# A change to a kernel

A Trainium2 kernel in raw Bass. Each change is traced through the code before it is run; then its result is given, and at the end why.

## The inputs

From the reference program:

~~~python
D_MODEL = 2048
BATCH = 1
SEQ = 512
DEPTH = 1
DEC_BATCH = 8
DEC_SEQ = 4
PAST_LEN = 1024
PAGE_SIZE = 128
N_HEADS = 8
N_KV_HEADS = 2
GQA = N_HEADS // N_KV_HEADS
HEAD_DIM = 128
ATTN_W = N_HEADS * HEAD_DIM
KV_W = N_KV_HEADS * HEAD_DIM
GATE_COLS = 3 * N_HEADS
BLOCK_CMP = 32
STRIDE_CMP = 16
CMP_HID = 256
SEL_BLOCK = 64
TOP_N = 16
WINDOW = 512
Q_BLOCK = 128
CONV_CH = D_MODEL - ATTN_W
CONV_W = 31
IN_COLS = ATTN_W + 6 * KV_W + GATE_COLS + 2 * CONV_CH
D_FF = 5632
FFN_CONV_W = 3
N_MEM = 256
MEM_HEADS = 4
MEM_HEAD_DIM = 128
MEM_W = MEM_HEADS * MEM_HEAD_DIM
ATTN_SCALE = HEAD_DIM ** -0.5
MEM_SCALE = MEM_HEAD_DIM ** -0.5
EPS = 1e-6
kernel_name = 'hymba_nsa_conformer_step'
~~~

The reference program's inputs, by name, type and shape:

~~~text
x_prompt: float32 [1, 512, 2048]
x_sample: float32 [8, 4, 2048]
cache_k_cmp: float32 [1, 80, 128, 2, 128]
cache_v_cmp: float32 [1, 80, 128, 2, 128]
cache_k_sel: float32 [1, 80, 128, 2, 128]
cache_v_sel: float32 [1, 80, 128, 2, 128]
cache_k_win: float32 [1, 8, 512, 2, 128]
cache_v_win: float32 [1, 8, 512, 2, 128]
state_conv: float32 [1, 8, 30, 1024]
state_ffn_conv: float32 [1, 8, 2, 5632]
cache_mem_k: float32 [1, 8, 256, 4, 128]
cache_mem_v: float32 [1, 8, 256, 4, 128]
page_table: int32 [8, 8]
mem_prompt: float32 [1, 256, 2048]
norm_mix_g: float32 [1, 2048]
w_in: float32 [1, 2048, 4632]
b_gate: float32 [1, 24]
cmp_k_pe: float32 [1, 32, 128]
cmp_k_w1: float32 [1, 4096, 256]
cmp_k_b1: float32 [1, 256]
cmp_k_w2: float32 [1, 256, 128]
cmp_v_pe: float32 [1, 32, 128]
cmp_v_w1: float32 [1, 4096, 256]
cmp_v_b1: float32 [1, 256]
cmp_v_w2: float32 [1, 256, 128]
conv_w: float32 [1, 31, 1024]
conv_b: float32 [1, 1024]
conv_ln_g: float32 [1, 1024]
conv_ln_b: float32 [1, 1024]
grp_norm_attn_g: float32 [1, 1024]
grp_norm_conv_g: float32 [1, 1024]
w_out: float32 [1, 2048, 2048]
norm_mem_g: float32 [1, 2048]
mem_norm_g: float32 [1, 2048]
w_mq: float32 [1, 2048, 512]
w_mk: float32 [1, 2048, 512]
w_mv: float32 [1, 2048, 512]
w_mo: float32 [1, 512, 2048]
norm_ffn_g: float32 [1, 2048]
w_ffn_gate: float32 [1, 2048, 5632]
w_ffn_up: float32 [1, 2048, 5632]
ffn_conv_w: float32 [1, 3, 5632]
ffn_conv_b: float32 [1, 5632]
w_ffn_down: float32 [1, 5632, 2048]
norm_final_g: float32 [2048]
~~~

## The kernel

This version passes the check below. Parts that the changes do not touch are left out, as marked.

~~~python
from contextlib import ExitStack
import numpy as np
import concourse.bass as bass
from concourse import mybir
F32 = mybir.dt.float32
I32 = mybir.dt.int32
ALU = mybir.AluOpType
ACT = mybir.ActivationFunctionType
AX_X = mybir.AxisListType.X
ds = bass.ds
P = 128
D = 2048
KT = D // P
SEQ = 512
NB, NT = 8, 4
SAMP = NB * NT
TOK = SEQ + SAMP
HALF = TOK // 2
QB = SEQ // P
HEADS, KV, GQA, DH = 8, 2, 4, 128
ATT = HEADS * DH
KVW = KV * DH
GATES = 3 * HEADS
CCH = D - ATT
CT = CCH // P
# ... lines 26 to 47 left out
T_Q, T_KC, T_VC, T_KS, T_VS, T_KW, T_VW = 0, 8, 10, 12, 14, 16, 18
N_QKV = 20
# ... lines 50 to 52 left out
PRODUCTS = 7
# ... lines 54 to 72 left out
    at, cols = {}, 0
    for n, a in parts.items():
        at[n] = (cols, cols + a.shape[1])
# ... lines 76 to 91 left out
def hybrid_step(nc, A, O):
    _, CONST_AT, _ = constants()
    NCONST = max(b for _, b in CONST_AT.values())
    with ExitStack() as ctx:
# ... lines 96 to 99 left out
        XR = sb("xT_region_b", [P, 2 * KT * TOK + 32])
        XT = XR[:, 0:KT * TOK].rearrange("p (a b) -> p a b", a=KT)
        RB = XR[:, KT * TOK + 32:]
        SPILL = nc.dram_tensor("residual_spill", (P, KT * TOK), F32, kind="Internal").ap()
        RC = sb("region_c", [P, N_QKV * TOK])
        RF = sb("region_f", [P, KT * TOK])
        RING = sb("weight_ring", [P, 4, 2048])
        VT = sb("v_tok", [P, 5, 4, DH])
        CST = sb("consts", [P, NCONST])
        ONES = sb("ones", [P, P])
# ... lines 110 to 116 left out
        SG = sb("scratch", [P, TOK])
# ... lines 118 to 123 left out
        PS = ctx.enter_context(nc.psum_tensor("ps", [P, 8, 512], F32))
        def cst(name, rows=P):
            a, b = CONST_AT[name]
            return CST[0:rows, a:b]
# ... lines 128 to 133 left out
        def flat(t, off, *shape, rows=P):
            n = int(np.prod(shape))
            v = t[0:rows, off:off + n]
            names = "abcd"[:len(shape)]
            if len(shape) == 1:
                return v
            return v.rearrange(f"p ({' '.join(names)}) -> p {' '.join(names)}", **dict(zip(names, shape)))
        def ring(k, *shape):
            return flat(RING[:, :, :].rearrange("p a b -> p (a b)"), k, *shape)
        def halves(ap):
            return ap.rearrange("p (h t) -> p h t", h=2)
        HTL = flat(RB, 0, KT, TOK)
        C = flat(RC, 0, N_QKV, TOK)
        MIX = flat(RF, 0, KT, TOK)
# ... lines 148 to 198 left out
        s_tr = sem("transposed")
# ... lines 200 to 202 left out
        s_rt = sem("root_ready")
# ... lines 204 to 225 left out
        jobs, total = {}, 0
# ... lines 227 to 233 left out
        def end_of(name):
            names = list(jobs)
            k = names.index(name)
            return jobs[names[k + 1]] if k + 1 < len(names) else total
# ... lines 238 to 243 left out
        OUT_PAIRS = KT // 2
# ... lines 245 to 295 left out
        def bank(k):
            return PS[:, 6 + k % 2, :]
# ... lines 298 to 330 left out
        def ucap_job(k):
            which, m = divmod(k - jobs["ucap"], 2)
# ... lines 333 to 373 left out
        s_pv = sem("values_summed")
# ... lines 375 to 382 left out
        s_xb = sem("residual_back")
# ... lines 384 to 387 left out
        VTF = VT[:, :, :, :].rearrange("p a b c -> p (a b c)")
        QA = flat(RB, 0, KV, P)
        QP = flat(RB, 256, KV, NB, 32)
        PSS = flat(RB, 768, KV, 1056)
        PSW = flat(RB, 2880, KV, 544)
        PSC = flat(RB, 3968, KV, 2, NC_S)
        PCT = flat(RB, 4220, KV, P)
        IMP = flat(RB, 4476, KV, N_SEL)
# ... lines 396 to 412 stand in the diff
        def key_chunk(c):
            if c < 8:
                return c // 4, c % 2, c % 4 // 2
            return (c - 8) // 2, c % 2, None
        def key_at(c, s=0):
            return jobs["s_ka"] + 4 * c + s if c < 4 else jobs["s_kb"] + 4 * (c - 4) + s
        def key_rows(c, s, a):
            which, kv, h = key_chunk(c)
            if h is None:
# ... lines 422 to 424 left out
        def pages(eng, name, slots, which, h, seqs, landed):
            for s in seqs:
                for k in range(4 * h, 4 * h + 4):
                    at = (4 * which + s) * PAGES + k
                    page = eng.value_load(PTB[0:1, at:at + 1], min_val=0, max_val=79)
                    eng.dma_start(slots[which][s][:, k * KVW:(k + 1) * KVW],
                                  A[name][0, ds(page, 1)].rearrange("o t k d -> (o t) (k d)")).then_inc(landed, 16)
        def window_rows(eng, name, slots, which, seqs):
            for s in seqs:
                eng.dma_start(slots[which][s], A[name][0, 4 * which + s].rearrange("(p t) k d -> p t (k d)", t=4)).then_inc(s_swn[which], 16)
        s_q = sem("sample_q_placed")
        s_s1 = sem("sample_first_scores")
        s_kt = sem("sample_keys_used")
# ... lines 438 to 441 left out
        s_so = sem("sample_values_summed")
        SQS = EX[:, 1, 0:CT * SAMP].rearrange("p (a t) -> p a t", a=CT)
        s_gsq = sem("attention_squares_ready")
        s_gad = sem("attention_squares_added")
        s_gss = sem("attention_squares_summed")
# ... lines 447 to 489 left out
        FFN_FIRST = (3, 4, 5, 1, 6, 2, 7)
        s_mrt = sem("memory_root")
        s_smx = sem("sample_neg_max")
        s_kmr = [sem(f"memory_key_rows{k}") for k in range(2)]
        s_vmr = [sem(f"memory_value_rows{k}") for k in range(2)]
        AT = flat(RC, 0, 8, TOK)
        ATS = [flat(RC, 4352 + 1088 * s, 4, HALF) for s in range(3)]
        GX = [flat(RC, 7616 + 562 * s, 2 + SEQ + NB * 6) for s in range(2)]
        FC = [flat(RC, 8740 + TOK * s, TOK) for s in range(2)]
        GSV = flat(RC, 9828, FT, 18)
# ... lines 500 to 506 stand in the diff
        MX, NM, SUM, FAC = stat(3, 12), stat(3, 12), stat(3, 12), stat(3, 12)
# ... lines 508 to 513 left out
        FR = flat(RF, 0, FF, rows=20)
# ... lines 515 to 520 left out
        s_prod = sem("ffn_products")
        s_wsum = sem("weight_sums")
        s_tsum = sem("token_sums")
        s_osum = sem("mix_token_sums")
# ... lines 525 to 542 left out
        def mem_job(k):
# ... lines 544 to 557 left out
            quarter = k - jobs["mvo"]
            src = bass.AP(PS, 512 * (6 + k % 2) + 16 * quarter, [[8 * 512, P], [P, MH], [SAMP + NT, 4], [1, NT]])
            return [(QM[:, :, SEQ + 16 * quarter:SEQ + 16 * quarter + 16].rearrange("p h (b t) -> p h b t", b=4), src)]
        def s_job(k):
            if jobs["s_cmp"] <= k < end_of("s_cmp"):
                kv, gated = divmod(k - jobs["s_cmp"], 2)
                dst = PCG[0:NC_S, kv, :] if gated else PCT[0:NC_S, kv, :]
# ... lines 565 to 571 stand in the diff
                         bank(k)[:, b % 4 * 32 + b // 4 * 16:][:, 0:16].rearrange("p (g t) -> p g t", g=GQA))
                        for b in range(4 * quarter, 4 * quarter + 4)]
            m = k - jobs["s_p"]
# ... lines 575 to 600 left out
        def wsum(ws, k, m):
            return ws[k].rearrange("p (m c) -> p m c", c=P)[:, 0:m, :]
# ... lines 603 to 611 left out
        def _(sp):
# ... lines 613 to 619 left out
            sp.dma_start(VECR[5:6, 0:ATT], A["grp_norm_attn_g"]).then_inc(s_vrow, 16)
            sp.dma_start(VECR[5:6, ATT:D], A["grp_norm_conv_g"]).then_inc(s_vrow, 16)
# ... lines 622 to 645 left out
            sp.dma_start(SPILL, XR[:, 0:KT * TOK]).then_inc(s_sp, 16)
# ... lines 647 to 678 left out
                    w1_slab(1, 1)
                    w1_slab(1, 3)
# ... lines 681 to 710 stand in the diff
                sp.dma_start(MR[tt], A["mem_prompt"][0, tt * P:(tt + 1) * P, :]).then_inc(s_mr, 16)
# ... lines 712 to 718 stand in the diff
                for j in range(4):
                    sp.wait_ge(s_used[j], SGR["mk"] + k)
# ... lines 721 to 749 left out
            for f0, n, gu, gd in ffn_plan:
                def load_gate_up(i, f0=f0, gu=gu):
                    for k in range(2):
                        for j in range(2):
# ... lines 754 to 756 left out
                            else:
                                sp.wait_ge(s_prod, i * (2 * PRODUCTS) + (PRODUCTS * (gu + k - 2) + (4, 7)[j]))
# ... lines 759 to 762 left out
                with sp.Fori(0, 4) as i:
                    for k in range(2):
                        for j in range(2):
                            sp.wait_ge(s_prod, i * (2 * PRODUCTS) + (PRODUCTS * (gd + k - 2) + (4, 7)[j]))
# ... lines 767 to 775 left out
        def _(pe):
# ... lines 777 to 801 left out
            def product(k, r, lhs, rhs):
                m = rhs.shape[1]
                for t in range(m):
                    mm = pe.matmul(prod(k, r), lhs[:, t, :], rhs[:, t, :], start=(t == 0), stop=(t == m - 1))
                mm.then_inc(s_prod, 1)
            def strassen(i, q, k, lo, hi, sums, ready, ws, clear=None, between=()):
# ... lines 808 to 817 left out
                pe.wait_ge(*ready[0])
# ... lines 819 to 825 left out
                    pe.wait_ge(s_part, i * 2 + q)
                pe.wait_ge(*ready[1])
# ... lines 828 to 833 stand in the diff
                pe.wait_ge(*ready[2])
                product(k, 2, wsum(ws, 1, m), sums[1])
                pe.wait_ge(s_wsum, i * 8 + (4 * q + 3))
                if k or again:
                    quad(2 if k else 5)
                pe.wait_ge(*ready[3])
# ... lines 840 to 847 stand in the diff
                product(k, 5, wsum(ws, 2, m), hi[:, :, HALF:TOK])
                if k:
                    quad(6)
                pe.wait_ge(*ready[5])
                if clear is not None:
                    turned(pe, clear)
                product(k, 6, w[:, 1, :, 1, :], sums[2])
# ... lines 855 to 906 left out
            def first_group():
                for j in range(4):
                    pe.wait_ge(s_slab[j], 16)
                    if j == 2:
                        pe.wait_ge(s_rt, 1)
# ... lines 912 to 1155 left out
            def values(u):
# ... lines 1157 to 1160 left out
                def product(m):
                    k = UJOB[u] + m
                    pe.wait_ge(s_te[k % 2], k // 2 + 1)
                    return pe.matmul(PS[:, 5, :], pieces[m][2], PT_[m][0:pieces[m][1], :], start=(m == 0), stop=(m == len(pieces) - 1))
# ... lines 1165 to 1173 left out
                product(len(pieces) - 1).then_inc(s_pv, 1)
# ... lines 1175 to 1181 left out
            def turn_keys(c):
                which, kv, h = key_chunk(c)
                if kv == 0:
# ... lines 1185 to 1193 stand in the diff
                    for a in range(4):
                        ins = turn(bank(k)[:, a * P:(a + 1) * P], key_rows(c, s, a))
                    ins.then_inc(s_tr, 1)
            def key_scores(c):
                which, kv, h = key_chunk(c)
                if c == 8:
                    pe.wait_ge(s_imr, 2)
# ... lines 1201 to 1207 stand in the diff
            pe.wait_ge(s_scr, 32)
            pe.wait_ge(s_ccr, 8)
# ... lines 1210 to 1229 left out
            for kv in range(KV):
                pe.matmul(PS[:, 4, 128 + kv * 32:128 + kv * 32 + N_SEL], PCT[0:NC_S, kv, :], cst("overlap", NC_S), start=True, stop=True).then_inc(s_im, 1)
# ... lines 1232 to 1234 left out
            for kv in range(KV):
                pe.matmul(PS[:, 5, 128 + kv * 32:128 + kv * 32 + N_SEL], cst("group"), IMP[:, kv, :], start=True, stop=True).then_inc(s_im, 1)
# ... lines 1237 to 1242 stand in the diff
                for kv in range(KV):
                    k = jobs["s_o"] + 2 * quarter + kv
                    tr_bank(k)
                    turn(bank(k)[:, 0:P], SOUT[:, quarter, kv, :]).then_inc(s_tr, 1)
            def strips(u, kv, probs, values, start=False, stop=False):
                for s in range(4):
                    mm = pe.matmul(PS[32 * s:32 * s + 32, 2 * u + kv, 0:DH], probs[:, 32 * s:32 * s + 32], values(s), start=start, stop=stop)
# ... lines 1250 to 1257 stand in the diff
                            mm = strips(u, kv, PTS[:, kv, a, :], lambda s: VSEL[u][s][:, at:at + DH])
                mm.then_inc(s_so, 1)
            def window_values(u):
                pe.wait_ge(s_swn[u], 128)
                for a in range(4):
                    for kv in range(KV):
                        mm = strips(u, kv, PTS[:, kv, 9 + a, :], lambda s: VWIN[u][s][:, a, kv * DH:(kv + 1) * DH], stop=(a == 3))
                mm.then_inc(s_so, 1)
            for kv in range(KV):
                pe.wait_ge(s_ss_, 2 + kv)
                for m in range(2):
                    k = jobs["s_p"] + 2 * kv + m
# ... lines 1270 to 1273 left out
            k = jobs["s_p"] + 4
            tr_bank(k)
            for kv in range(KV):
                ins = turn(bank(k)[0:SAMP, kv * P:(kv + 1) * P], PSS[:, kv, PAST:PAST + SAMP])
            ins.then_inc(s_tr, 1)
            for u in range(2):
                for kv in range(KV):
                    strips(u, kv, PCG[0:NC_S, kv, :], lambda s: VC[0:NC_S, (4 * u + s) * KV + kv, :], start=True)
            turned(pe, jobs["s_p"] + 5)
            for u in range(2):
# ... lines 1284 to 1289 stand in the diff
                tr_bank(k)
                for a in range(4):
                    ins = turn(bank(k)[:, a * P:(a + 1) * P], PSW[:, kv, a * P:(a + 1) * P])
                ins.then_inc(s_tr, 1)
            k = jobs["s_p"] + 7
            tr_bank(k)
# ... lines 1296 to 1311 stand in the diff
                for kt in range(CT):
                    mm = pe.matmul(PS[:, 5, 0:SAMP], ONES[:, :], SQS[:, kt, :], start=(kt == 0), stop=(kt == CT - 1))
                mm.then_inc(s_gss, 1)
            o_ready = [(s_h, HBASE["gattn"]), (s_h, HBASE["mem"]), (s_osum, 2), (s_osum, 3), (s_osum, 1), (s_osum, 4)]
            def out_pairs(i):
                for k in range(2):
                    between = (lambda: rows_turned(1), sample_squares_summed) if type(i) is int and k == 0 else ()
                    strassen(i, k, k, MIX[:, CT:KT, :], C[:, 0:CT, :], OTS, o_ready, OWS, between=between)
            steps(pe, 4, out_pairs, peel=True)
            pe.wait_ge(s_quad, PRODUCTS * OUT_PAIRS)
# ... lines 1322 to 1566 left out
        def _(act):
            def turned_tile(k, job):
                if k % 2 == 0:
                    act.wait_ge(s_tr, k + 1)
                    for dst, src in job(k):
                        ins = act.activation(dst, src, ACT.Copy)
                    ins.then_inc(s_te[0], 1)
# ... lines 1574 to 1648 left out
            for g in range(5):
                if 1 <= g <= 3:
                    for k in range(2):
# ... lines 1652 to 1661 left out
                        if g == 2 and k == 1:
                            for kt in range(CT):
                                act.wait_ge(s_yl, kt + 1)
                                act.activation(MIX[:, CT + kt, :], MIX[:, CT + kt, :], ACT.Silu, bias=CONVP[:, kt, 33:34]).then_inc(s_y, 1)
                        if g == 3 and k == 0:
                            squares("gconv", 3, lambda kt: MIX[:, CT + kt, :], lambda kt: act.wait_ge(s_y, kt + 1))
# ... lines 1668 to 1670 left out
                for j in range(4):
                    act.wait_ge(s_used[j], SGR["qkv"] + 1 + g)
                    act.activation(halves(C[:, 4 * g + j, :]), PAIR[j], ACT.Copy).then_inc(s_ps[j], 1)
# ... lines 1674 to 1693 left out
            for p_ in range(4):
# ... lines 1695 to 1702 left out
                for f in range(HT):
                    act.activation(HOD[f][:, 0:width], PS[:, 3 * f, 0:width], ACT.Copy).then_inc(s_my, 1)
# ... lines 1705 to 1720 left out
            for u in range(10):
                if u >= 2:
                    v = u - 2
                    if v:
                        act.wait_ge(s_pv, v)
# ... lines 1726 to 1728 left out
                    act.wait_ge(s_pv, v + 1)
                    act.activation(C[:, kv * GQA:(kv + 1) * GQA, qb * P:(qb + 1) * P],
                                   PS[:, 5, :].rearrange("p (g q) -> p g q", g=GQA), ACT.Copy).then_inc(s_ov, 1)
                if u < 8:
                    n = (UNITS[u][1] + 1) * P
                    act.wait_ge(s_nm, u + 1)
                    for h in range(GQA):
                        for br, (a, m) in enumerate(((0, n), (512, n), (1024, NC_P))):
                            v, c = PBUF[u % 3][:, h, a:a + m], 3 * h + br
# ... lines 1738 to 1745 stand in the diff
                    return
                if c == 0:
                    act.wait_ge(s_ov, 8)
                    act.wait_ge(s_rs, 3)
                if c >= 3:
                    act.wait_ge(s_gad, c - 2)
                act.activation(SQ[c % 2][:, 0:SEQ] if c else SG[:, 0:SEQ], C[:, c, 0:SEQ], ACT.Square).then_inc(s_gsq, 1)
# ... lines 1753 to 1757 left out
            act.wait_ge(s_smx, 1)
# ... lines 1759 to 1762 left out
            turned_tiles("s_cmp", s_job)
            for c in range(4, 9):
                keys_copied(c)
            act.wait_ge(s_smx, 2)
            exps(PSS[:, 0, :], 0, 2)
            keys_copied(9)
            act.wait_ge(s_smx, 3)
            exps(PSS[:, 1, :], 1, 2)
            keys_copied(10)
            keys_copied(11)
# ... lines 1773 to 1785 stand in the diff
            for k in range(jobs["s_o"] + 2, end_of("s_o")):
                turned_tile(k, s_job)
            turned(act, end_of("s_o"))
            act.wait_ge(s_gad, CT - 1)
            act.activation(SQS, C[:, 0:CT, SEQ:TOK], ACT.Square).then_inc(s_gsq, 1)
            act.wait_ge(s_gss, 2)
            act.activation(SG[:, SEQ:TOK], PS[:, 5, 0:SAMP], ACT.Sqrt, bias=cst("eps"), scale=1.0 / ATT).then_inc(s_grt, 1)
# ... lines 1793 to 1802 left out
            act.activation(MRT, MSQ, ACT.Sqrt, bias=cst("eps"), scale=1.0 / D).then_inc(s_mrt, 1)
# ... lines 1804 to 1815 left out
            for kind, dst in ((0, KMT), (1, VMT)):
                act.wait_ge(s_used[3], SGR["mk"] + kind + 1)
                act.activation(dst, PS[:, 2 * kind:2 * kind + 2, :], ACT.Copy).then_inc(s_mke, 1)
# ... lines 1819 to 1821 left out
            for q in (QMEM, QMEM + 1):
                act.wait_ge(s_qq, PRODUCTS * (q - 1) + 2)
                act.wait_ge(s_qp, PRODUCTS * q + 1)
                act.activation(QX, q_bank(q, 0), ACT.Copy).then_inc(s_qx, 1)
# ... lines 1826 to 1838 left out
            def mem_out(u):
                act.wait_ge(s_mpv, u + 1)
                act.activation(QM[:, :, u * P:(u + 1) * P], PS[:, 4, :].rearrange("p (h q) -> p h q", h=MH),
                               ACT.Copy).then_inc(s_mov, 1)
# ... lines 1843 to 1882 left out
            for f0, n, gu, gd in ffn_plan:
# ... lines 1884 to 1902 left out
                def final_square(t):
# ... lines 1904 to 1906 left out
                    act.activation(SQF[t % 2] if t else SG[:, :], XT[:, t, :], ACT.Square).then_inc(s_fsq, 1)
                ticks_at_last = FFN_TICKS - 32
                for i in range(4):
                    first_product(0, gd + 2 * i, 0)
                    for t in range(4 * i - 4, 4 * i) if i else ():
                        final_square(t)
                        act.wait_ge(s_fsq, t + 1)
                        act.activation(XT[:, t, :], XT[:, t, :], ACT.Copy, scale=VEC[:, t, 4:5]).then_inc(s_fg, 1)
# ... lines 1915 to 1923 left out
            act.activation(FRT[0:SAMP, 4:5], PS[0:SAMP, 5, 4:5], ACT.Sqrt, bias=cst("eps", SAMP), scale=1.0 / D).then_inc(s_frt, 1)
            act.activation(FRT[:, 0:4], PS[:, 5, 0:4], ACT.Sqrt, bias=cst("eps"), scale=1.0 / D).then_inc(s_frt, 1)
            act.wait_ge(s_frs, 2)
            turned(act, end_of("y"))
            for tt in range(5):
                n = P if tt < 4 else SAMP
                act.activation(YR[tt][0:n, 0:1024], YR[tt][0:n, 0:1024], ACT.Copy, scale=FRS[0:n, tt:tt + 1]).then_inc(s_ya, 1)
        @block.vector
        def _(dve):
            own = Chain(dve, s_dv)
            def turned_tile(k, job):
                if k % 2 == 1:
                    dve.wait_ge(s_tr, k + 1)
                    for dst, src in job(k):
                        ins = dve.tensor_copy(dst, src)
                    ins.then_inc(s_te[1], 1)
# ... lines 1940 to 1943 left out
            def inverse_root():
                roots[0] += 1
                dve.wait_ge(s_rt, roots[0])
                dve.reciprocal(RS[:, :], SG[:, :]).then_inc(s_rs, 1)
# ... lines 1948 to 1951 left out
            def weight_sums(i, q, k, m, ws):
# ... lines 1953 to 1958 left out
                if begun:
                    dve.wait_ge(s_prod, i * (2 * PRODUCTS) + (PRODUCTS * (q - 1) + (6 if type(i) is int and q == OUT_PAIRS + 1 else 5)))
                dve.tensor_tensor(s1, a21, a22, ALU.add).then_inc(s_wsum, 1)
                dve.wait_ge(s_wsum, i * 8 + (4 * q + 1))
                if type(i) is int and q == OUT_PAIRS:
                    dve.tensor_tensor(a21, a11, a21, ALU.subtract).then_inc(s_wsum, 1)
                    dve.tensor_tensor(s2, s1, a11, ALU.subtract).then_inc(s_wsum, 1)
                    dve.wait_ge(s_wsum, 4 * q + 3)
                else:
                    dve.tensor_tensor(s2, s1, a11, ALU.subtract).then_inc(s_wsum, 1)
                    dve.tensor_tensor(a21, a11, a21, ALU.subtract).then_inc(s_wsum, 1)
                    dve.wait_ge(s_wsum, i * 8 + (4 * q + 2))
                if begun:
# ... lines 1972 to 1978 stand in the diff
            def middle(i, q, k):
                done(i, q, 2)
                dve.tensor_tensor(U2, prod(k, 2), X1, ALU.add).then_inc(s_quad, 1)
                done(i, q, 3)
                sums(i, q, 2)
# ... lines 1984 to 2015 left out
            for kt in range(1, KT):
# ... lines 2017 to 2019 left out
                dve.tensor_tensor(SG[:, :], SG[:, :], SQ[kt % 2], ALU.add).then_inc(s_xad, 1)
# ... lines 2021 to 2038 left out
            def conv_tiles(i):
                loop = Chain(dve, s_cvl, i * STEPS)
                for t in range(2):
# ... lines 2042 to 2047 left out
                    if type(i) is int and t == 0:
                        dve.wait_ge(s_used[1], 1)
                        dve.tensor_tensor(halves(SG[:, :]), PAIR[1], halves(RS[:, :]), ALU.mult).then_inc(s_g0, 1)
# ... lines 2051 to 2083 left out
            b11, b12, b21, b22 = [HTL[:, 8 * j:8 * j + 8, h * HALF:(h + 1) * HALF] for j in range(2) for h in range(2)]
# ... lines 2085 to 2317 left out
            for u in range(10):
# ... lines 2319 to 2321 left out
                if u >= 2:
                    v = u - 2
                    if v:
                        dve.wait_ge(s_pv, v)
# ... lines 2326 to 2335 left out
            dve.wait_ge(s_pv, 8)
# ... lines 2337 to 2343 left out
            for kv in range(KV):
                diag = bass.AP(XR, KT * TOK + 32 + 256 + NB * 32 * kv, [[2 * KT * TOK + 32, P], [4 * 32 + 16, 2], [32, 4], [1, 16]])
                ins = dve.tensor_copy(diag, QA[:, kv, :].rearrange("p (s u r) -> p u s r", s=4, u=2))
                if kv == 0:
# ... lines 2348 to 2355 stand in the diff
                    dve.wait_ge(s_gsq, c + 1)
                    if c >= 2:
                        dve.wait_ge(s_gad, c - 1)
                    dve.tensor_tensor(SG[:, 0:SEQ], SG[:, 0:SEQ], SQ[c % 2][:, 0:SEQ], ALU.add).then_inc(s_gad, 1)
            keys_copied(0)
            zeros = cst("mask")[:, 4:4 + NC_S]
# ... lines 2362 to 2369 left out
            dve.tensor_scalar(SNM[:, 0:2], SMC, -SCALE, None, ALU.mult).then_inc(s_smx, 1)
# ... lines 2371 to 2402 left out
            def page_largest(kv):
# ... lines 2404 to 2410 left out
                dve.tensor_scalar(SNM[:, 2 + kv:3 + kv], SNM[:, 2 + kv:3 + kv], -SCALE, None, ALU.mult).then_inc(s_smx, 1)
# ... lines 2412 to 2420 left out
            dve.wait_ge(s_kt, 7)
            page_largest(0)
            keys_copied(8)
            dve.wait_ge(s_kt, 8)
# ... lines 2425 to 2430 left out
            dve.wait_ge(s_kt, 12)
            for k in range(jobs["s_p"], jobs["s_p"] + 5):
                turned_tile(k, s_job)
            head = cst("mask")[:, 0:WIN].rearrange("p (c t) -> p t c", t=4)
            for kv in range(KV):
                own.tick(dve.tensor_tensor_reduce(PSW[:, kv, 0:WIN].rearrange("p (t c) -> p t c", t=4),
                                                  PS[:, 4 + kv, :].rearrange("p (t c) -> p t c", t=4), head, 1.0, NEG, ALU.add, ALU.max,
                                                  SMW[:, kv, 0:1]))
# ... lines 2439 to 2444 stand in the diff
            own.step(dve.tensor_tensor(SFC[:, 4:6], SFC[:, 4:6], GSMP[:, :, 2], ALU.mult))
            for kv in range(KV):
                ins = dve.tensor_scalar(PSW[:, kv, :], PSW[:, kv, :], SFC[:, 4 + kv:5 + kv], None, ALU.mult)
# ... lines 2448 to 2480 stand in the diff
            turned(dve, end_of("s_o"))
            late = C[:, 0:CT, SEQ:TOK]
            own.step(dve.tensor_tensor(late, late, RS[:, SEQ:TOK].unsqueeze(1).broadcast_to([P, CT, SAMP]), ALU.mult))
            own.step(dve.tensor_tensor(late, late, VEC[:, 0:CT, 5:6].broadcast_to([P, CT, SAMP]), ALU.mult))
            dve.tensor_tensor(OTS[1][:, :, cut:], b22[:, :, cut:], OTS[0][:, :, cut:], ALU.subtract).then_inc(s_osum, 1)
            dve.tensor_tensor(b12[:, :, cut:], b22[:, :, cut:], b12[:, :, cut:], ALU.subtract).then_inc(s_osum, 1)
            dve.wait_ge(s_osum, 2)
            dve.tensor_tensor(OTS[2][:, :, cut:], b21[:, :, cut:], OTS[1][:, :, cut:], ALU.subtract).then_inc(s_osum, 1)
# ... lines 2489 to 2494 left out
            dve.wait_ge(s_xb, 32)
# ... lines 2496 to 2509 left out
            def add_square(which, kt):
                if kt > 1:
                    dve.wait_ge(s_nac, which * (KT - 1) + kt - 1)
                dve.wait_ge(s_nsq, which * KT + kt + 1)
                dve.tensor_tensor(SG[:, :], SG[:, :], SQ[kt % 2], ALU.add).then_inc(s_nac, 1)
# ... lines 2515 to 2521 left out
            b11, b12, b21, b22 = [HTL[:, 8 * j:8 * j + 8, h * HALF:(h + 1) * HALF] for j in range(2) for h in range(2)]
            dve.tensor_tensor(MQT[0], b12, b11, ALU.subtract).then_inc(s_qsum, 1)
            dve.wait_ge(s_qsum, 5)
            dve.tensor_tensor(MQT[1], b22, MQT[0], ALU.subtract).then_inc(s_qsum, 1)
            dve.tensor_tensor(b12, b22, b12, ALU.subtract).then_inc(s_qsum, 1)
            dve.wait_ge(s_qsum, 6)
            dve.tensor_tensor(MQT[2], b21, MQT[1], ALU.subtract).then_inc(s_qsum, 1)
# ... lines 2529 to 2585 left out
            b11, b12, b21, b22 = [HTL[:, 8 * j:8 * j + 8, h * HALF:(h + 1) * HALF] for j in range(2) for h in range(2)]
# ... lines 2587 to 2648 left out
            for f0, n, gu, gd in ffn_plan:
                def gate_up(i, f0=f0, gu=gu, ticks=ticks):
# ... lines 2651 to 2707 left out
                    dve.tensor_tensor(t4, a1[:, lo], t2, ALU.subtract).then_inc(s_at, 1)
# ... lines 2709 to 2726 left out
            for t in (KT - 2, KT - 1):
                dve.wait_ge(s_fad, t - 1)
                dve.wait_ge(s_fsq, t + 1)
                dve.tensor_tensor(SG[:, :], SG[:, :], SQF[t % 2], ALU.add).then_inc(s_fad, 1)
# ... lines 2731 to 2745 left out
        def _(pool):
            pool.memset(ONES[:, :], 1.0).then_inc(s_ones, 1)
# ... lines 2748 to 2753 left out
            for kt in range(1, CT):
# ... lines 2755 to 2757 left out
                pool.tensor_tensor(ACC, ACC if kt > 1 else MIX[:, CT, :], MIX[:, CT + kt, :], ALU.add).then_inc(s_xad, 1)
# ... lines 2759 to 2774 left out
            pool.wait_ge(s_ptb, 16)
            pool.wait_ge(s_sp, 16)
# ... lines 2777 to 2793 stand in the diff
            pool.wait_ge(s_mst, 32)
            for n, o in (("cache_k_win", 16), ("cache_v_win", 17)):
# ... lines 2796 to 2800 left out
            for t in range(1, KT - 2):
# ... lines 2802 to 2804 left out
                pool.tensor_tensor(SG[:, :], SG[:, :], SQF[t % 2], ALU.add).then_inc(s_fad, 1)
# ... lines 2806 to 2833 left out
~~~

## The check

Each version is built for the chip and then run in the instruction-level simulator with its race detector on. The run must end, and the outputs must be finite and agree with the reference within bounds. A version can fail by a data race, a semaphore race, a deadlock, NaN or inf, wrong values, a read of memory that it has not written, or a refusal by the build. The simulator fills memory that was never written with NaN and refuses most reads of bytes that still belong to an earlier tile.

## Change 1, to the kernel above

~~~diff
--- before.py
+++ after.py
@@ -396,17 +396,19 @@
         PEN = flat(RB, 4512, KV, 16)
         SEQL = flat(RB, 4544, KV, 2, 14)
         PTS = flat(RB, 4608, KV, 14, P)
-        PCG = flat(RC, (T_VS) * TOK, KV, P)
+        PCG = ring(7680, KV, P)
         SOUT = flat(RB, 768, 2, KV, DH)
-        TKEY = [flat(RF, 2304, 2048), flat(RB, 4608, 2048), flat(RB, 6656, 2048)]
+        TKEY = [flat(RB, 4608, 2048), flat(RB, 6656, 2048)]
         LATE = T_KC * TOK
         KRAW = [[flat(XR, 4352, 2048), flat(XR, 6400, 2048), ring(4608, 2048), flat(RC, LATE, 2048)],
                 [ring(0, 2048), ring(2048, 2048), flat(XR, 0, 2048), flat(XR, 2048, 2048)]]
-        WRAW = [[flat(VTF, 0, 4, KVW), flat(VTF, 1024, 4, KVW), flat(RC, LATE, 4, KVW), flat(RC, LATE + 1024, 4, KVW)],
-                [flat(XR, 4352 + 1024 * s, 4, KVW) for s in range(4)]]
-        VSEL = [KRAW[1], [ring(4608, 2048), flat(VTF, 0, 2048), flat(XR, 4352, 2048), flat(XR, 6400, 2048)]]
-        VWIN = [[flat(RC, LATE, 4, KVW), flat(RC, LATE + 1024, 4, KVW), flat(RF, 2304, 4, KVW), flat(RF, 3328, 4, KVW)],
-                [flat(XR, 1024 * s, 4, KVW) for s in range(4)]]
+        EARLY = T_VS * TOK
+        WRAW = [[flat(RF, 2304, 4, KVW), flat(RF, 3328, 4, KVW), ring(6656, 4, KVW), flat(RC, EARLY, 4, KVW)],
+                [flat(VTF, 0, 4, KVW), flat(VTF, 1024, 4, KVW), flat(RC, LATE, 4, KVW), flat(RC, LATE + 1024, 4, KVW)]]
+        VSEL = [[flat(XR, 4352, 2048), flat(XR, 6400, 2048), ring(0, 2048), ring(2048, 2048)],
+                [ring(4608, 2048), flat(XR, 0, 2048), flat(XR, 2048, 2048), flat(RF, 2304, 2048)]]
+        VWIN = [[flat(RC, LATE, 4, KVW), flat(RC, LATE + 1024, 4, KVW), flat(RC, EARLY, 4, KVW), flat(VTF, 0, 4, KVW)],
+                [ring(6656, 4, KVW), flat(VTF, 1024, 4, KVW), flat(XR, 4352, 4, KVW), flat(XR, 5376, 4, KVW)]]
         s_spg = [[sem(f"sample_pages_loaded{k}{h}") for h in range(2)] for k in range(2)]
         s_ppg = [sem(f"sample_pages_loaded_by_pool{k}") for k in range(3)]
         s_swn = [sem(f"sample_window_rows_loaded{k}") for k in range(2)]
@@ -500,7 +502,8 @@
         FP = flat(VTF, 1024, FT, 20)
         HTS = [flat(RF, 2176 * s, 8, HALF) for s in range(3)]
         WS = [flat(RF, 6528, 1024), flat(RF, 7552, 1024), flat(VTF, 0, 1024)]
-        OTS = [flat(RC, 4352 + 2176 * s, 8, HALF) for s in range(3)]
+        OTS = [flat(RC, at, 8, HALF) for at in (8704, 6528, 4352)]
+        OUT_FIRST = (1, 2, 4, 5, 3, 6, 7)
         OWS = [flat(RB, 6144, 1024), flat(RB, 7168, 1024), flat(VTF, 0, 1024)]
         EXF = EX[:, :, :].rearrange("p a b -> p (a b)")
         X1, U2, U3, U4 = EXF[:, 40:312], EXF[:, 312:584], EXF[:, 860:1132], EXF[:, 1132:1404]
@@ -565,7 +568,7 @@
                 return [(dst, bank(k)[0:NC_S, 0:P])]
             if k < end_of("s_kb"):
                 c, s = divmod(k - (jobs["s_ka"] if k < end_of("s_ka") else jobs["s_kb"] - 16), 4)
-                return [(TKEY[c % 3][:, 512 * s:512 * (s + 1)], bank(k))]
+                return [(TKEY[c % 2][:, 512 * s:512 * (s + 1)], bank(k))]
             if k >= jobs["s_o"]:
                 quarter, kv = divmod(k - jobs["s_o"], 2)
                 return [(C[:, kv * GQA:(kv + 1) * GQA, SEQ + b * NT:SEQ + (b + 1) * NT],
@@ -681,30 +684,36 @@
             sp.wait_ge(s_tr, end_of("cmp"))
             for h in range(2):
                 pages(sp, "cache_k_sel", KRAW, 0, h, range(4), s_spg[0][h])
+            window_rows(sp, "cache_k_win", WRAW, 0, range(4))
             sp.wait_ge(s_pv, 8)
             for h in range(2):
-                pages(sp, "cache_k_sel", KRAW, 1, h, (0, 1), s_spg[1][h])
-            window_rows(sp, "cache_k_win", WRAW, 0, (0, 1))
-            sp.wait_ge(s_tr, key_at(3, 3) + 1)
-            window_rows(sp, "cache_k_win", WRAW, 0, (2, 3))
-            window_rows(sp, "cache_k_win", WRAW, 1, range(4))
+                pages(sp, "cache_k_sel", KRAW, 1, h, (0,), s_spg[1][h])
+            window_rows(sp, "cache_k_win", WRAW, 1, (0, 1))
+            for h in range(2):
+                sp.wait_ge(s_tr, key_at(1 + 2 * h, 3) + 1)
+                window_rows(sp, "cache_k_win", WRAW, 1, (2 + h,))
+                pages(sp, "cache_v_sel", VSEL, 0, h, (0,), s_spg[0][h])
             for h in range(2):
                 sp.wait_ge(s_tr, key_at(5 + 2 * h, 3) + 1)
-                pages(sp, "cache_v_sel", VSEL, 0, h, (0, 1), s_spg[0][h])
-            sp.wait_ge(s_kt, 10)
-            window_rows(sp, "cache_v_win", VWIN, 0, range(4))
+                pages(sp, "cache_v_sel", VSEL, 0, h, (2,), s_spg[0][h])
+                pages(sp, "cache_v_sel", VSEL, 1, h, (1,), s_spg[1][h])
+            sp.wait_ge(s_tr, key_at(9, 3) + 1)
+            window_rows(sp, "cache_v_win", VWIN, 0, (2,))
             for h in range(2):
-                pages(sp, "cache_v_sel", VSEL, 1, h, (0, 1), s_spg[1][h])
+                pages(sp, "cache_v_sel", VSEL, 1, h, (3,), s_spg[1][h])
+            sp.wait_ge(s_tr, key_at(11, 3) + 1)
+            window_rows(sp, "cache_v_win", VWIN, 0, (0, 1, 3))
+            window_rows(sp, "cache_v_win", VWIN, 1, (0, 1))
             w_halves = w_tiles(w_out).rearrange("p (j m) n -> p j m n", j=2)
             def load_out(k, j, cols):
                 sp.dma_start(RING[:, 2 * k + j, :].rearrange("p (m n) -> p m n", m=8),
                              w_halves[:, 1 - j, :, cols]).then_inc(s_fw[k][j], 16)
             sp.wait_ge(s_so, 1)
-            window_rows(sp, "cache_v_win", VWIN, 1, range(4))
+            window_rows(sp, "cache_v_win", VWIN, 1, (2, 3))
             for j in range(2):
                 load_out(0, j, slice(0, 256))
-            sp.wait_ge(s_so, 3)
             for j in range(2):
+                sp.wait_ge(s_so, 2 + 2 * j)
                 load_out(1, j, slice(256, 512))
             turned(sp, end_of("s_o"))
             for tt in range(2):
@@ -712,7 +721,7 @@
             with sp.Fori(0, 3) as i:
                 for k in range(2):
                     for j in range(2):
-                        sp.wait_ge(s_prod, i * (2 * PRODUCTS) + (PRODUCTS * k + (4, 7)[j]))
+                        sp.wait_ge(s_prod, i * (2 * PRODUCTS) + (PRODUCTS * k + (5, 7)[j]))
                         load_out(k, j, ds(i * 512 + (512 + k * 256), 256))
             sp.wait_ge(s_prod, PRODUCTS * OUT_PAIRS)
             for k, n in enumerate(("w_mk", "w_mv")):
@@ -828,6 +837,11 @@
                 product(k, 1, w[:, 1, :, 0, :], hi[:, :, 0:HALF])
                 if between:
                     between[1]()
+                fifth = type(i) is int and q == 0
+                if fifth:
+                    pe.wait_ge(s_wsum, 1)
+                    pe.wait_ge(*ready[4])
+                    product(k, 4, wsum(ws, 0, m), sums[0])
                 pe.wait_ge(s_wsum, i * 8 + (4 * q + 2))
                 if k or again:
                     quad(1 if k else 3)
@@ -840,8 +854,9 @@
                 product(k, 3, w[:, 0, :, 1, :], lo[:, :, HALF:TOK])
                 if k or again:
                     quad(3 if k else 6)
-                pe.wait_ge(*ready[4])
-                product(k, 4, wsum(ws, 0, m), sums[0])
+                if not fifth:
+                    pe.wait_ge(*ready[4])
+                    product(k, 4, wsum(ws, 0, m), sums[0])
                 pe.wait_ge(s_wsum, i * 8 + (4 * q + 4))
                 if k or again:
                     quad(5 if k else 7)
@@ -1185,9 +1200,9 @@
                     if h is None:
                         pe.wait_ge(s_swn[which], 64)
                     else:
-                        pe.wait_ge(s_spg[which][h], 128 if which else 256)
+                        pe.wait_ge(s_spg[which][h], 64 if which else 256)
                         if which:
-                            pe.wait_ge(s_ppg[h], 128)
+                            pe.wait_ge(s_ppg[h], 192)
                 for s in range(4):
                     k = key_at(c, s)
                     tr_bank(k)
@@ -1201,7 +1216,7 @@
                 turned(pe, key_at(c, 3) + 1)
                 for s in range(4):
                     mm = pe.matmul(PS[32 * s:32 * s + 32, 4 + kv if h is None else 2 * kv + h, :], QP[:, kv, 4 * which + s, :],
-                                   TKEY[c % 3][:, 512 * s:512 * (s + 1)], start=(which == 0), stop=(which == 1))
+                                   TKEY[c % 2][:, 512 * s:512 * (s + 1)], start=(which == 0), stop=(which == 1))
                 mm.then_inc(s_kt, 1)
             turn_keys(0)
             pe.wait_ge(s_q, 1)
@@ -1237,6 +1252,11 @@
             for c in range(6, 12):
                 turn_keys(c)
                 key_scores(c - 1)
+            pe.wait_ge(s_smx, 3)
+            pe.wait_ge(s_gad, CT - 1)
+            for h in range(2):
+                mm = pe.matmul(PS[:, 2 + h, 128:384], ONES[:, :], SG[:, h * 256:(h + 1) * 256], start=True, stop=True)
+            mm.then_inc(s_gss, 1)
             key_scores(11)
             def rows_turned(quarter):
                 pe.wait_ge(s_sor, quarter + 1)
@@ -1250,8 +1270,8 @@
                 return mm
             def page_values(u):
                 for h in range(2):
-                    pe.wait_ge(s_spg[u][h], 256 if u else 384)
-                    pe.wait_ge(s_ppg[2 if u else h], 256)
+                    pe.wait_ge(s_spg[u][h], 192 if u else 384)
+                    pe.wait_ge(s_ppg[h if u else 2], 256 if u else 384)
                     for a in range(4 * h, 4 * h + 4):
                         for kv in range(KV):
                             at = a * KVW + kv * DH
@@ -1284,6 +1304,7 @@
                 for kv in range(KV):
                     strips(u, kv, PTS[0:SAMP, kv, 8, :], lambda s: VT[0:SAMP, 4, kv, :])
             page_values(0)
+            page_values(1)
             pe.wait_ge(s_ss_, 4)
             for kv in range(KV):
                 k = jobs["s_p"] + 5 + kv
@@ -1296,16 +1317,13 @@
             for kv in range(KV):
                 ins = turn(bank(k)[0:SAMP, kv * P:(kv + 1) * P], PSW[:, kv, WIN:WIN + SAMP])
             ins.then_inc(s_tr, 1)
-            pe.wait_ge(s_gad, CT - 1)
-            pe.matmul(PS[:, 4, 0:SEQ], ONES[:, :], SG[:, 0:SEQ], start=True, stop=True).then_inc(s_gss, 1)
             turned(pe, end_of("s_p"))
             for u in range(2):
                 for kv in range(KV):
                     strips(u, kv, PTS[0:SAMP, kv, 13, :], lambda s: VT[0:SAMP, 4, 2 + kv, :])
             window_values(0)
-            page_values(1)
+            window_values(1)
             rows_turned(0)
-            window_values(1)
             def sample_squares_summed():
                 turned(pe, end_of("s_o"))
                 pe.wait_ge(s_gsq, CT + 1)
@@ -1738,8 +1756,8 @@
                             act.activation(v, v, ACT.Exp, bias=NM[:, u % 3, c:c + 1], scale=SCALE,
                                            accum_out=SUM[:, u % 3, c:c + 1]).then_inc(s_ex, 1)
             def keys_copied(c):
-                if c >= 3:
-                    act.wait_ge(s_kt, c - 2)
+                if c >= 2:
+                    act.wait_ge(s_kt, c - 1)
                 for k in range(key_at(c), key_at(c, 3) + 1):
                     turned_tile(k, s_job)
                 if c >= CT:
@@ -1773,13 +1791,13 @@
             act.wait_ge(s_kt, 12)
             for k in range(jobs["s_p"], jobs["s_p"] + 5):
                 turned_tile(k, s_job)
+            act.wait_ge(s_gss, 1)
+            act.activation(SG[:, 0:SEQ].rearrange("p (h t) -> p h t", h=2), PS[:, 2:4, 128:384], ACT.Sqrt, bias=cst("eps"), scale=1.0 / ATT).then_inc(s_rt, 1)
             act.wait_ge(s_smx, 4)
             for kv in range(KV):
                 exps(PSW[:, kv, :], kv, 4)
             for k in range(jobs["s_p"] + 5, end_of("s_p")):
                 turned_tile(k, s_job)
-            act.wait_ge(s_gss, 1)
-            act.activation(SG[:, 0:SEQ], PS[:, 4, 0:SEQ], ACT.Sqrt, bias=cst("eps"), scale=1.0 / ATT).then_inc(s_rt, 1)
             for k in range(jobs["s_o"], jobs["s_o"] + 2):
                 turned_tile(k, s_job)
             first_product(0, 0, 0)
@@ -1972,7 +1990,7 @@
                     dve.wait_ge(s_prod, i * (2 * PRODUCTS) + (PRODUCTS * (q - 1) + 6))
                 dve.tensor_tensor(s4, a12, s2, ALU.subtract).then_inc(s_wsum, 1)
             def done(i, q, r):
-                at = FFN_FIRST[r] if type(i) is int and q == OUT_PAIRS else r + 1
+                at = FFN_FIRST[r] if type(i) is int and q == OUT_PAIRS else OUT_FIRST[r] if type(i) is int and q == 0 else r + 1
                 dve.wait_ge(s_prod, i * (2 * PRODUCTS) + (PRODUCTS * q + at))
             def sums(i, q, r):
                 dve.wait_ge(s_quad, i * (2 * PRODUCTS) + (PRODUCTS * q + r))
@@ -2348,8 +2366,8 @@
                     own.step(ins)
             ins.then_inc(s_q, 1)
             def keys_copied(c):
-                if c >= 3:
-                    dve.wait_ge(s_kt, c - 2)
+                if c >= 2:
+                    dve.wait_ge(s_kt, c - 1)
                 for k in range(key_at(c), key_at(c, 3) + 1):
                     turned_tile(k, s_job)
                 if 1 <= c < CT:
@@ -2439,6 +2457,8 @@
             own.wait()
             own.step(dve.tensor_reduce(SNM[:, 4:6], SMW, AX_X, ALU.max))
             dve.tensor_scalar(SNM[:, 4:6], SNM[:, 4:6], -SCALE, None, ALU.mult).then_inc(s_smx, 1)
+            b11, b12 = [MIX[:, CT:KT, h * HALF:(h + 1) * HALF] for h in range(2)]
+            dve.tensor_tensor(OTS[0], b12, b11, ALU.subtract).then_inc(s_osum, 1)
             dve.wait_ge(s_se, 6)
             own.step(dve.tensor_scalar(SFC[:, 4:6], SSM[:, 4:6], 1e-30, None, ALU.max))
             own.step(dve.reciprocal(SFC[:, 4:6], SFC[:, 4:6]))
@@ -2448,33 +2468,29 @@
                 if kv == 0:
                     own.step(ins)
             ins.then_inc(s_ss_, 1)
-            for k in range(jobs["s_p"] + 5, end_of("s_p")):
-                turned_tile(k, s_job)
             roots[0] += 1
             dve.wait_ge(s_rt, roots[0])
             dve.reciprocal(RS[:, 0:SEQ], SG[:, 0:SEQ]).then_inc(s_rs, 1)
+            for k in range(jobs["s_p"] + 5, end_of("s_p")):
+                turned_tile(k, s_job)
             dve.wait_ge(s_rs, roots[0])
             for kt in range(CT):
                 dve.scalar_tensor_tensor(out=C[:, kt, 0:SEQ], in0=C[:, kt, 0:SEQ], scalar=VEC[:, kt, 5:6], in1=RS[:, 0:SEQ],
                                          op0=ALU.mult, op1=ALU.mult).then_inc(s_h, 1)
-            b11, b12 = [MIX[:, CT:KT, h * HALF:(h + 1) * HALF] for h in range(2)]
             b21, b22 = [C[:, 0:CT, h * HALF:(h + 1) * HALF] for h in range(2)]
             cut = SEQ - HALF
-            def rows_copied(u):
-                dve.wait_ge(s_so, 2 * u + 2)
+            for u in range(2):
+                dve.wait_ge(s_so, 3 + u)
                 dve.tensor_copy(SOUT[:, u, :, :], PS[:, 2 * u:2 * u + 2, 0:DH]).then_inc(s_sor, 1)
-            rows_copied(0)
-            dve.tensor_tensor(OTS[0], b12, b11, ALU.subtract).then_inc(s_osum, 1)
+            for k in range(jobs["s_o"], jobs["s_o"] + 2):
+                turned_tile(k, s_job)
             dve.wait_ge(s_h, HBASE["mem"])
             dve.wait_ge(s_osum, 1)
             own.step(dve.tensor_tensor(OTS[1][:, :, 0:cut], b22[:, :, 0:cut], OTS[0][:, :, 0:cut], ALU.subtract))
             own.tick(dve.tensor_tensor(b12[:, :, 0:cut], b22[:, :, 0:cut], b12[:, :, 0:cut], ALU.subtract))
+            for k in range(jobs["s_o"] + 2, end_of("s_o")):
+                turned_tile(k, s_job)
             own.step(dve.tensor_tensor(OTS[2][:, :, 0:cut], b21[:, :, 0:cut], OTS[1][:, :, 0:cut], ALU.subtract))
-            for quarter in range(2):
-                if quarter:
-                    rows_copied(1)
-                for k in range(jobs["s_o"] + 2 * quarter, jobs["s_o"] + 2 * quarter + 2):
-                    turned_tile(k, s_job)
             weight_sums(0, 0, 0, 8, OWS)
             dve.wait_ge(s_grt, 1)
             own.step(dve.reciprocal(RS[:, SEQ:TOK], SG[:, SEQ:TOK]))
@@ -2777,17 +2793,22 @@
             pool.wait_ge(s_pv, 6)
             for h in range(2):
                 pages(pool, "cache_k_sel", KRAW, 1, h, (2, 3), s_ppg[h])
+            pool.wait_ge(s_pv, 8)
+            for h in range(2):
+                pages(pool, "cache_k_sel", KRAW, 1, h, (1,), s_ppg[h])
+            for h in range(2):
+                pool.wait_ge(s_tr, key_at(1 + 2 * h, 3) + 1)
+                pages(pool, "cache_v_sel", VSEL, 0, h, (1,), s_ppg[2])
+                pages(pool, "cache_v_sel", VSEL, 1, h, (0,), s_ppg[2])
             for h in range(2):
                 pool.wait_ge(s_tr, key_at(5 + 2 * h, 3) + 1)
-                pages(pool, "cache_v_sel", VSEL, 0, h, (2, 3), s_ppg[h])
-            pool.wait_ge(s_tr, key_at(11, 3) + 1)
-            for h in range(2):
-                pages(pool, "cache_v_sel", VSEL, 1, h, (2, 3), s_ppg[2])
+                pages(pool, "cache_v_sel", VSEL, 0, h, (3,), s_ppg[2])
+                pages(pool, "cache_v_sel", VSEL, 1, h, (2,), s_ppg[h])
             MID = KT * TOK // 2
-            pool.wait_ge(s_so, 3)
+            pool.wait_ge(s_so, 2)
+            pool.dma_start(XR[:, 0:MID], SPILL[:, 0:MID]).then_inc(s_xb, 16)
+            pool.wait_ge(s_so, 4)
             pool.dma_start(XR[:, MID:KT * TOK], SPILL[:, MID:KT * TOK]).then_inc(s_xb, 16)
-            pool.wait_ge(s_so, 4)
-            pool.dma_start(XR[:, 0:MID], SPILL[:, 0:MID]).then_inc(s_xb, 16)
             for k, dst in enumerate((KMT, VMT)):
                 pool.wait_ge(s_mke, k + 1)
                 store(O[10 + k][0, 0].rearrange("(a p) h d -> p a (h d)", p=P), dst, s_mst)
~~~

### Trace

1. Hunks in order.
- Views: PCG to ring 7680; TKEY from three slots to two; WRAW, VSEL and VWIN remapped over RF, RING, RC, XR and VTF.
- OTS reversed to RC 8704, 6528, 4352. OUT_FIRST is added. `s_job` uses `TKEY[c % 2]`.
- sp: page and window loads resplit; `load_out(1, j)` waits `2 + 2 * j`; the ring reload waits 5 instead of 4.
- Strassen: product 4 moves earlier when `fifth`.
- pe: counts 64/192 for keys and 192/384/256 for values. The ones matmul of the squares moves before `key_scores(11)`, into PS banks 2 and 3, columns 128:384. Page and window values are reordered.
- act: `keys_copied` waits `c - 1`; the Sqrt moves before the window exps and reads `PS[:, 2:4, 128:384]`.
- dve: OTS[0] is earlier; the reciprocal and row copies are reordered.
- pool: loads resplit, residual halves swapped.

2. Load counts. One `pages` call adds 4 × 16 = 64 per sequence and half.
- `s_spg[0][h]`: keys 256, then VSEL 0 sequences 0 and 2 give 384.
- `s_spg[1][h]`: 64, then sequences 1 and 3 give 192.
- `s_ppg[h]`: 128 + 64 = 192, then VSEL 1 sequence 2 gives 256.
- `s_ppg[2]`: three calls over both halves give 384, and page_values(0) waits for it before page_values(1) reads VSEL[1][0].
- `s_swn[u]`: 64 for keys, 128 with values.

Can a value load meet a key wait early? VSEL 1 loads on `s_spg[1][h]` follow `key_at(5 + 2 * h, 3) + 1`, after PE passed its wait of 64. VSEL 0 follows `key_at(1 + 2 * h, 3) + 1` likewise. The counts agree.

3. Does a load overwrite rows still to be turned?
- VSEL[0][0] is XR 4352, the place of KRAW[0][0]. Half h fills columns 1024h to 1024h+1024, and chunks 0, 1 (h=0) and 2, 3 (h=1) are turned by the awaited jobs.
- VSEL[1][1] at XR 0 replaces KRAW[1][2] after chunks 5 and 7.
- VSEL[1][3] at RF 2304 replaces WRAW[0][0] and [1] after chunk 9.
- VWIN[0][3] and VWIN[1][1] replace VTF rows after chunk 11.
- WRAW[1][2] and [3] split RC 4352 and 5376 after the two halves of KRAW[0][3].

Every reuse of the key rows in these buffers is behind a turned key. The users of RF 2304, ring 6656 and RC 7616 before `end_of("cmp")` stand in lines left out.

4. Releases after the values. `s_so` now counts page 0, page 1, window 0, window 1.
- `load_out(0, j)` fills ring 0..4096 at 1; VSEL[0][2] and [3] are done.
- `load_out(1, 0)` fills 4096..6144 at 2; VSEL[1][0] is done.
- `load_out(1, 1)` fills 6144..8192 at 4; VWIN[1][0] and PCG are done.
- XR 0..4352 returns at 2, the upper half at 4, after VWIN[1][2] and [3].

PCG at 7680..7936 begins exactly where WRAW[0][2] ends (6656 + 1024). Closed by those waits.

5. Two TKEY slots. Chunk c reuses the slot of c - 2, and `s_kt >= c - 1` means scores c - 2 have finished. For c = 6..11 PE does `turn_keys(c)`, then `key_scores(c - 1)`. At c = 6 the copy needs `s_kt` 5, which is key_scores(4), issued before turn_keys(6). At c = 11 it needs key_scores(9), issued before turn_keys(11). There is no cycle in the printed loop; the order for the first chunks is left out.

6. Does the added PE wait block? `s_gad >= 7` comes from seven adds for c = 1..7, and `s_smx >= 3` from the page maxima before the last chunks. Neither needs key_scores(11). The `s_smx` wait also lets dve finish with the page scores before banks 2 and 3 are overwritten. The wait before the matmul is sound.

7. What follows that matmul in banks 2 and 3? Its reader is act, `PS[:, 2:4, 128:384]`, after `s_gss` 1. On act it stands after `s_kt` 12 and the tiles of jobs s_p to s_p+4.

PE, having turned s_p+4, goes straight on to `strips(u, kv, PCG[0:NC_S, kv, :], ..., start=True)`. These write `PS[32 * s:32 * s + 32, 2 * u + kv, 0:DH]`: u = 0 takes banks 0 and 1, u = 1 takes banks 2 and 3, in all four quadrants.

Is any wait on the Sqrt between them? `turned(pe, jobs["s_p"] + 5)` comes after these strips and concerns tile copies. `s_ss_` 2 and 3 come from softmax work ahead of the Sqrt. `s_rt` is awaited by dve, and PE's next indirect dependence on it is the much later `s_h`. Nothing orders the Sqrt with the strips.

8. Are disjoint columns enough? Columns 0:128 and 128:384 share no bytes, and `start=True` clears bits, not data, so the sums survive. But the Trainium skill's PSUM page says that a TensorE write and a ScalarE read in one bank and quadrant collide even at disjoint columns, that the hardware does not arbitrate, and that the read mostly gets wrong data.

Timing by hand: after the last transpose act copies its tile and then reads 512 columns in the Sqrt. Meanwhile PE issues eight small matmuls for u = 0 and eight for u = 1, then the fresh-value strips and the page values in the same banks. The overlap is likely, and unordered on every schedule. The former place, bank 4, was not written by those strips.

9. Remaining places. OTS[0] at RC 8704..10880 covers the T_KW and T_VW tiles. dve writes it after `s_smx` 4, past `s_kt` 12 and the window score reduction. OTS[1] and OTS[2] are written after `s_so` 4, when VWIN[0] has been read.

Product order for the peeled pair is 0, 1, 4, 2, 3, 5, 6. Positions by r are 1, 2, 4, 5, 3, 6, 7, which is OUT_FIRST. The reload wait of 5 covers product 3, the last reader of weight half 0.

Product 4 now precedes `s_osum` 2, which dve raised only after `s_grt`. If prod(0, 4) lay in bank 5 it would meet act's read of the sample sums, but the banks of `prod` are left out.

10. Weighing. Counts, slot reuse and the new product order hold in the printed lines. The fault found is the unordered Sqrt read of PSUM banks 2 and 3 against the compressed-value strips for u = 1. The bytes are disjoint, so a detector that looked only at bytes would let it through; at bank granularity it is a conflict. The forecast is a race report on PSUM, with a pass as the main alternative.

Verdict before the run: it fails with a data race (chance of passing: 42 in 100).

### Result

The version failed with a data race.

~~~text
PsumBankConflict: PSUM bank conflict (core 0): Activation READ(ps) and the earlier PE WRITE(ps) both use PSUM bank 2, partitions 0-31, and nothing orders them: the earlier instruction is PE instruction #2667 and engine Activation is only synchronized with PE instructions through #2658.
Prior Instruction I-6999 :  PE Matmult out=[dt.float32@ps_set+1024:[[4096, 32], [1, 128]]] in=[dt.float32@region_f_set+1024:[[8704, 63], [1, 128]], dt.float32@weight_ring_set+7680:[[8192, 63], [1, 32]]] start_tensor_calc=True stop_tensor_calc=False tile_size=(64, 32) tile_position=(0, 0) 
Current Instruction I-11683 : ACT Activation wait:S[attention_squares_summed]>=1 out=[dt.float32@scratch_set:[[544, 128], [1, 512]]] in=[dt.float32@ps_set+1152:[[4096, 128], [512, 2], [1, 256]], dt.float32@consts_set+1107:[[1108, 128], [1, 1]], 0.0009765625, 0] func=ActivationFunctionType.Sqrt  update:S[root_ready]++1
~~~

## Trying a fix

Step 7 found it: Activation I-11683 is the moved Sqrt, I-6999 a `PCG` strip of `u = 1` in bank 2, partitions 0-31. Activation knows PE through #2658, not #2667. The Sqrt must precede a copy that the strips' path already awaits.

~~~diff
--- before.py
+++ after.py
@@ -1790,8 +1790,8 @@
             keys_copied(11)
             act.wait_ge(s_kt, 12)
+            act.wait_ge(s_gss, 1)
+            act.activation(SG[:, 0:SEQ].rearrange("p (h t) -> p h t", h=2), PS[:, 2:4, 128:384], ACT.Sqrt, bias=cst("eps"), scale=1.0 / ATT).then_inc(s_rt, 1)
             for k in range(jobs["s_p"], jobs["s_p"] + 5):
                 turned_tile(k, s_job)
-            act.wait_ge(s_gss, 1)
-            act.activation(SG[:, 0:SEQ].rearrange("p (h t) -> p h t", h=2), PS[:, 2:4, 128:384], ACT.Sqrt, bias=cst("eps"), scale=1.0 / ATT).then_inc(s_rt, 1)
             act.wait_ge(s_smx, 4)
             for kv in range(KV):
~~~

Act now issues the Sqrt before its first `s_p` copy. PE reuses banks 6 and 7 alternately, so turning jobs `s_p` + 3 and + 4 likely waits for the copies of + 1 and + 2, one of which is act's, whichever the parity. The strips follow. `s_gss` 1 is raised before `s_kt` 12, so no cycle arises. Left-out `tr_bank`, and a hidden conflict of the early product 4 in bank 5, are the remaining risks. Chance of passing: 76 in 100.

The patched version passed the check.

The pass confirms that the Sqrt ahead of the `s_p` copies is ordered before the strips, and the check reports no second fault; the patched version was not run on a chip. The patch cures the fault and keeps the change's columns and early matmul. ACT's copies of `s_p` to `s_p`+4 now queue behind the Sqrt. "The Sqrt must precede a copy" is too strong: a PE wait on the Sqrt's own increment could also order the pair. The left-out `tr_bank` was guessed at, as "likely" says.

## Why change 1 failed

The deciding rule, in the message and on the Trainium skill's PSUM page, goes by bank and quadrant, so disjoint columns do not help. That page records hardware errors and wrong reads for such pairs, so a chip can be harmed too when the two overlap in time. Before the change the sums stood in `PS[:, 4, 0:SEQ]`, and the strips write only banks 0 to 3.

The trace in hindsight. Steps 7 and 8 decided it: no PE wait on the Sqrt, and disjoint columns still share a bank. The result settles that the check works by bank. False: step 7, "PE's next indirect dependence on it is the much later `s_h`". On dve the copies of the odd jobs from `s_p`+5 on now follow its wait on `s_rt`, and PE waits for them in `turned(pe, end_of("s_p"))`; even earlier, `pe.wait_ge(s_ss_, 4)` needs window exps that ACT issues after the Sqrt. Both waits still stand after the PCG strips, so the verdict is not touched. Step 8's likely overlap in time was not measured. Steps 3, 5 and 9 rested partly on left-out lines: early users of reused buffers, the first chunks, and the banks of `prod`. The patched version passed with all of these as they were, so the check found no fault in them.

To carry over. When a PSUM result moves to spare columns of a bank, check that its writer and its reader are each ordered with every access by another engine to that bank and quadrant, not only with those that touch its columns.
